# Two modulated layers with attention, recurrent-style and spatial-gating branches

A Trainium2 kernel in raw Bass, and a series of changes to it. Each change is traced through the code, then its result is given.

SP streams the modulation and projection weights in `STREAM` order through the three slots of `raw`; each load raises `raw_in[n % RAW]`, and a slot is refilled only when `ada_used` or `w_lo_ready` shows its last item consumed. Pool builds constants such as `ident` and `ones`, and PE transposes and multiplies into the PSUM tensors `acc` and `work`. ACT evacuates PSUM, evaluates the table functions and makes the high parts of the operands, while DVE makes the low parts with `minus` and does the normalisations and modulation. Every engine runs its own instruction stream, and the named semaphores are what order one engine's reads and writes against another's.

## The inputs

The reference program's inputs, by name, type and shape:

~~~text
x: float32 [1, 512, 1024]
c: float32 [1, 1024]
ln_g: float32 [2, 1024]
ada_w: float32 [2, 1024, 3072]
ada_b: float32 [2, 3072]
w_in: float32 [2, 1024, 3072]
w_out: float32 [2, 1024, 1024]
a_q_g: float32 [1, 64]
a_k_g: float32 [1, 64]
b_conv_w: float32 [1, 4, 512]
b_conv_b: float32 [1, 512]
b_wq: float32 [1, 128, 4, 4]
b_wk: float32 [1, 128, 4, 4]
b_wv: float32 [1, 128, 4, 4]
b_w_gates: float32 [1, 1536, 8]
b_b_gates: float32 [1, 8]
b_out_g: float32 [1, 512]
b_skip: float32 [1, 512]
c_ln_g: float32 [1, 1024]
c_ln_b: float32 [1, 1024]
c_ws: float32 [1, 8, 128, 128]
c_bs: float32 [1, 8, 128]
~~~

## The kernel

This version passes the check below. Parts that the changes do not touch are left out, as marked.

~~~python
from contextlib import ExitStack
import concourse.bass as bass
from concourse import mybir
F32 = mybir.dt.float32
F32R = mybir.dt.float32r
BF16 = mybir.dt.bfloat16
ALU = mybir.AluOpType
ACT = mybir.ActivationFunctionType
AX_X = mybir.AxisListType.X
P = 128
D = 1024
T = 512
KT = D // P
NT = T // P
CH = 512
KH = 4
AH = 8
DA = 64
MH = 4
VP = 130
NEG = -1e30
RAW = 3
SPLIT = 2
LNEXP = "natural_log_exp_and_others"
CHUNKS = [
# ... lines 26 to 34 left out
HALVES = [(c, kh) for c in range(len(CHUNKS)) for kh in CHUNKS[c][3]]
NHALF = len(HALVES)
ADA_FIRST = [(0, 2), (0, 3), (0, 0), (0, 1)]
ADA_LATER = [(0, 4), (0, 5), (1, 2), (1, 3), (1, 0), (1, 1), (1, 4), (1, 5)]
ADA = ADA_FIRST + ADA_LATER
GATE_ITEMS = [n for n, (_, cc) in enumerate(ADA) if cc >= 4]
MOD_ITEMS = [n for n, (_, cc) in enumerate(ADA) if cc < 4]
ADA_SLOT = {n: (2 * (n - 4), 1) for n in range(4, 12)} | {10: (13, 0), 11: (14, 1)}
ADA_USE_SLOT = {n: (s, g + 1) for n, (s, g) in ADA_SLOT.items()} | {10: (16, 2), 11: (17, 2)}
def plan_stream():
    stream = [("ada", n) for n in range(2 * len(ADA_FIRST))]
    stream.insert(4, ("w", 0))
    ada = 2 * len(ADA_FIRST)
    for w in range(1, NHALF):
        stream.append(("w", w))
        if w % 2 == 1 and ada < 2 * len(ADA):
            stream += [("ada", ada), ("ada", ada + 1)]
            ada += 2
    return stream
STREAM = plan_stream()
PLACE = {item: n for n, item in enumerate(STREAM)}
ROWS = {}
for _name, _rows in (("ada_b", 48), ("ln_g", 16), ("conv_w", 16), ("conv_b", 4), ("out_g", 4),
                     ("skip", 4), ("c_ln_g", 8), ("q_g", 1), ("k_g", 1)):
    ROWS[_name] = (sum(r for _, r in ROWS.values()), _rows)
NROWS = sum(r for _, r in ROWS.values())
UNITS = [(2 * p + e, i, e) for p in range(AH // 2) for i in range(NT) for e in range(2)]
NU = len(UNITS)
S_ORDER = (0, 1, 3, 2)
PAD = 256
def PT_ON_ACT(u):
    return UNITS[u][1] == 3
LAG = 2
ATT_SLOTS = {}
# ... lines 69 to 72 left out
YA_SPLIT = {8 * p + 11: p for p in range(3)} | {NU + LAG: 3}
Y_ORDER = (4, 5, 6, 7, 0, 1, 2, 3)
ATT_SLOTS[(12, 2)] = list(range(ATT_SLOTS[(12, 2)][0], NU + LAG + 1))
def build(nc, x, c, ln_g, ada_w, ada_b, w_in, w_out, a_q_g, a_k_g, b_conv_w, b_conv_b, b_wq, b_wk, b_wv,
          b_w_gates, b_b_gates, b_out_g, b_skip, c_ln_g, c_ln_b, c_ws, c_bs, out):
    with ExitStack() as ctx:
        def sb(name, shape, dt=F32):
            return ctx.enter_context(nc.sbuf_tensor(name, shape, dt))
        def sem(name):
            return ctx.enter_context(nc.semaphore(name))
        acc = [ctx.enter_context(nc.psum_tensor(f"acc{g}", [P, 512], F32)) for g in range(4)]
        work = [ctx.enter_context(nc.psum_tensor(f"work{g}", [P, 512], F32)) for g in range(4)]
# ... lines 85 to 138 left out
        bs_bc = gate_bc[:, :].rearrange("p (g t) -> p g t", g=8)
        expw = probs[:, :, :].rearrange("p a b -> p (a b)")
        xn = xc[:, :, :].rearrange("p (a b) t -> p a (b t)", a=2)
        gates_t = conv[:, 3, :]
        run = conv[0:4, 0:3, :].rearrange("p a t -> p (a t)").rearrange("p (b n) -> p b n", b=2)
        rows = probs[:, 2, 0:P]
        c_row = conv[0:KT, 0, 0:P]
        block_diag = wts[:, 512:640].rearrange("p (b o) -> p b o", o=4)
        wqkv = wts[:, 640:688].rearrange("p (m h o) -> p m h o", m=3, h=4)
        wg_pad = num[:, :, :].rearrange("p a b -> p (a b)")[:, 1040:1424].rearrange("p (b r) -> p b r", r=32)
        tmp = conv
        OFF = [0, 512, 896, 1152]
        def col(name, n, k=1):
            r = ROWS[name][0] + n
            return cols[:, r:r + k]
# ... lines 154 to 156 left out
        even_half_done, acc_ready = sem("even_half_done"), sem("acc_ready")
        acc_freed_act, acc_freed_dve = sem("acc_freed_act"), sem("acc_freed_dve")
        rows_in, x_in, small_in, ws_in, wg_in = (sem("rows_in"), [sem(f"x_in{t}") for t in range(NT)],
                                                 sem("small_in"), sem("ws_in"), sem("wg_in"))
        consts, pool_step, dve_step, act_step = sem("consts"), sem("pool_step"), sem("dve_step"), sem("act_step")
        wg_zero, pool_prep = sem("wg_zero"), sem("pool_prep")
        rows_t, cols_ready = sem("rows_t"), sem("cols_ready")
        c_in, c_psum, c_ready = sem("c_in"), sem("c_psum"), sem("c_ready")
        ss_ready, ln_ready, xn_ready = sem("ss_ready"), sem("ln_ready"), sem("xn_ready")
        var_ready = sem("var_ready")
        xt_psum, xt_evac = sem("xt_psum"), sem("xt_evac")
        wm_psum, wm_evac, sg_psum0, sg_ready = sem("wm_psum"), sem("wm_evac"), sem("sg_psum0"), sem("sg_ready")
        ada_evac, modc_psum, mod_ready = sem("ada_evac"), sem("modc_psum"), sem("mod_ready")
        gate_b_in, gate_psum, gate_ready = sem("gate_b_in"), sem("gate_psum"), sem("gate_ready")
        h_exact, h_hi, h_ready = sem("h_exact"), sem("h_hi"), sem("h_ready")
        conv_step, xc_ready = sem("conv_step"), sem("xc_ready")
        wvt_psum, wvt_ready, eff_psum, eff_ready = (sem("wvt_psum"), sem("wvt_ready"), sem("eff_psum"),
                                                    sem("eff_ready"))
        mv_psum, mv_evac, mqk_psum, mqk_evac = sem("mv_psum"), sem("mv_evac"), sem("mqk_psum"), sem("mqk_evac")
        skip_done = sem("skip_done")
        g_psum, g_evac, gt_psum, gt_abs, gt_ln, lf_ready = (sem("g_psum"), sem("g_evac"), sem("gt_psum"),
                                                            sem("gt_abs"), sem("gt_ln"), sem("lf_ready"))
# ... lines 179 to 210 left out
        def landed(eng, item):
            n = PLACE[item]
            eng.wait_ge(raw_in[n % RAW], 16 * (n // RAW + 1))
            return n % RAW
        def half_done(eng, w):
            if w % 2:
                eng.wait_ge(acc_ready, 4 * (w // 2) + 4)
            else:
                eng.wait_ge(even_half_done, w // 2 + 1)
        DVE_CHUNKS = [n for n, ch in enumerate(CHUNKS) if ch[5] in ("y0", "y1")]
        def acc_free(eng, chunk, g):
            before = sum(n < chunk for n in DVE_CHUNKS)
            if chunk in DVE_CHUNKS:
                eng.wait_ge(acc_freed_dve, 4 * before + g + 1)
            else:
                eng.wait_ge(acc_freed_act, 4 * (chunk - before) + g + 1)
        def what(w):
            return CHUNKS[HALVES[w][0]][5]
        block = ctx.enter_context(nc.Block())
        @block.sync
        def _(sp):
            for t in range(NT):
                sp.dma_start(xres[:, t, :], x_view[:, t, :]).then_inc(x_in[t], 16)
            for n, (kind, m) in enumerate(STREAM):
                if n >= RAW:
                    before = STREAM[n - RAW]
                    if before[0] == "ada":
                        sp.wait_ge(ada_used, before[1] + 1)
                    else:
                        sp.wait_ge(w_lo_ready, before[1] + 1)
                if kind == "ada":
                    layer, cc = ADA[m // 2]
                    src = ada_views[layer][:, KH * (m % 2):KH * (m % 2) + KH, CH * cc:CH * cc + CH]
                else:
                    chunk, kh = HALVES[m]
                    mat, layer, cc = CHUNKS[chunk][:3]
                    src = w_views[mat][layer][:, KH * kh:KH * kh + KH, CH * cc:CH * cc + CH]
                    if m == 15:
                        sp.wait_ge(s_psum, NU)
                        for t in range(NT):
                            sp.dma_start(xres[:, t, :], x_view[:, t, :]).then_inc(x_in[t], 16)
                sp.dma_start(raw[:, n % RAW, :, :], src).then_inc(raw_in[n % RAW], 16)
            for cc in range(2):
                for t in range(NT):
                    sp.wait_ge(out_ready, 4 * cc + t + 1)
                    sp.dma_start(out_view[:, t, CH * cc:CH * cc + CH],
                                 xres[:, t, CH * cc:CH * cc + CH]).then_inc(stored, 16)
            sp.wait_ge(stored, 16 * 8)
        @block.gpsimd
        def _(pool):
            count = [0]
            def link(ins):
                count[0] += 1
                ins.then_inc(pool_step, 1)
                pool.wait_ge(pool_step, count[0])
            link(pool.memset(ident[:], 0.0))
            pool.affine_select(out=ident[:], in_=ident[:], compare_op=ALU.not_equal, fill=1.0, base=0,
                               pattern=[[-1, P]], channel_multiplier=1).then_inc(consts, 1)
            link(pool.memset(c_pad[:], 0.0))
            pool.memset(ones[:], 1.0).then_inc(consts, 1)
            link(pool.memset(wg_pad, 0.0))
            pool.dma_start(wg_pad[:, :, 0:8], b_w_gates[0].rearrange("(b p) r -> p b r", p=P)).then_inc(wg_in, 16)
            pool.dma_start(ws_raw, c_ws[0].rearrange("g t s -> t g s")).then_inc(ws_in, 16)
            pool.dma_start(lnb_bc, c_ln_b[0:1, :].to_broadcast((P, D))).then_inc(small_in, 16)
            pool.dma_start(gate_bc[:, :], c_bs[0:1].rearrange("a g t -> a (g t)").to_broadcast((P, D))).then_inc(small_in, 16)
            pool.dma_start(bg_bc[:, :], b_b_gates[0:1, :].to_broadcast((P, 8))).then_inc(small_in, 16)
            for m, w in enumerate((b_wq, b_wk, b_wv)):
                pool.dma_start(wqkv[:, m, :, :],
                               w[0].rearrange("(h b) i o -> (b i) h o", h=4)).then_inc(small_in, 16)
            link(pool.memset(ident_bf[:], 0.0))
            pool.affine_select(out=ident_bf[:], in_=ident_bf[:], compare_op=ALU.not_equal, fill=1.0, base=0,
                               pattern=[[-1, P]], channel_multiplier=1).then_inc(consts, 1)
            link(pool.memset(causal_bf[:], 0.0))
            pool.affine_select(out=causal_bf[:], in_=causal_bf[:], compare_op=ALU.is_ge, fill=NEG, base=0,
                               pattern=[[-1, P]], channel_multiplier=1).then_inc(consts, 1)
            link(pool.memset(upper[:], 1.0))
            pool.affine_select(out=upper[:], in_=upper[:], compare_op=ALU.is_ge, fill=0.0, base=0,
                               pattern=[[1, P]], channel_multiplier=-1).then_inc(consts, 1)
            pool.wait_ge(ws_in, 16)
            pool.affine_select(out=ws_raw, in_=ws_raw, compare_op=ALU.is_ge, fill=0.0, base=0,
                               pattern=[[0, 8], [-1, P]], channel_multiplier=1).then_inc(pool_prep, 1)
            link(pool.memset(block_diag, 1.0))
            link(pool.affine_select(out=block_diag, in_=block_diag, compare_op=ALU.is_ge, fill=0.0, base=0,
# ... lines 294 to 307 left out
            pool.affine_select(out=head_sel[:], in_=head_sel[:], compare_op=ALU.not_equal, fill=1.0, base=0,
                               pattern=[[-1, MH], [0, P]], channel_multiplier=1).then_inc(pool_prep, 1)
            link(pool.memset(gate_sel[:], 0.0))
            for g in range(4):
# ... lines 312 to 316 left out
            def gate_bias(n):
                layer, cc = ADA[n]
                pool.wait_ge(ada_evac, n + 1)
                if n > GATE_ITEMS[0]:
                    pool.wait_ge(gate_b_in, 16 * GATE_ITEMS.index(n))
                pool.dma_start(ada_row[1:2, n % 2, :], ada_b[layer:layer + 1, CH * cc:CH * cc + CH]).then_inc(gate_b_in, 16)
            gate_bias(4)
            gate_bias(5)
            pool.wait_ge(xc_ready, MH)
            pool.memset(run[:, :, 0:PAD], 0.0).then_inc(pool_prep, 1)
            for h in range(MH):
                for n, s in enumerate(S_ORDER):
                    pool.wait_ge(wt_mult, NT * h + n + 1)
                    blk = wts[:, OFF[s]:OFF[s] + P]
                    pool.affine_select(out=blk, in_=blk, compare_op=ALU.is_ge, fill=0.0, base=0,
                                       pattern=[[1, P]], channel_multiplier=-1).then_inc(wt_ready, 1)
            pool.wait_ge(st_psum, 4 * MH)
            pool.wait_ge(wt_ready, NT * MH)
            for e in range(2):
                if e:
                    pool.wait_ge(qt_zero, 1)
                pool.memset(xres[64 - 64 * e:P - 64 * e, :, CH * e:CH * e + CH], 0.0).then_inc(qt_zero, 1)
            gate_bias(10)
            gate_bias(11)
        @block.tensor
        def _(pe):
            def group(w, g):
# ... lines 344 to 349 left out
                for i in range(KH):
# ... lines 351 to 353 left out
                    if name == "y0" and chunk == 6 and g == 0:
                        pe.wait_ge(y_ready, (k - KH if kh else k + KH) + 1)
                    if name == "cv" and chunk == 8 and i == 0 and kh == 0:
                        pe.wait_ge(h1_ready, g + 1)
# ... lines 358 to 371 left out
                elif g == 3:
                    last.then_inc(even_half_done, 1)
            def ada_pair(n, bank):
                for kh in range(2):
                    s = landed(pe, ("ada", 2 * n + kh))
                    for j in range(4):
                        last = pe.matmul(bank[32 * j:32 * j + 32, :], c_pad[:, KH * kh + j, :], raw[:, s, j, :],
                                         start=kh == 0, stop=kh == 1, tile_position=(0, 32 * j))
                        if j == 3 and kh == 0:
                            last.then_inc(ada_used, 1)
                last.then_inc(ada_used, 1)
            def mod_cols(n, bank):
                pe.wait_ge(ada_evac, n + 1)
                for q in range(4):
                    last = pe.matmul(bank[:, q:q + 1], ada_row[:, n % 2, P * q:P * q + P], ones[:, 0:1],
                                     start=True, stop=True)
                last.then_inc(modc_psum, 1)
            def gate_row(n, bank):
                pe.wait_ge(ada_evac, n + 1)
                pe.wait_ge(gate_b_in, 16 * (GATE_ITEMS.index(n) + 1))
                pe.matmul(bank[:, :], ones[:, :], ada_row[:, n % 2, :], start=True, stop=True).then_inc(gate_psum, 1)
            pe.wait_ge(consts, 2)
            pe.wait_ge(c_in, 16)
            pe.transpose(work[2][:, 0:KT], c_row, ident[0:KT, 0:KT]).then_inc(c_psum, 1)
            for t in range(NT):
                pe.wait_ge(xn_ready, t + 1)
                for hf in range(2):
                    n = 2 * t + hf
                    if n >= 4:
                        pe.wait_ge(xt_evac, n - 3)
                    for q in range(4):
                        k = 4 * hf + q
                        last = pe.transpose(acc[n % 4][:, P * q:P * q + P], xres[:, t, P * k:P * k + P], ident[:, :])
                    last.then_inc(xt_psum, 1)
            pe.wait_ge(rows_in, 16 * 11)
            pe.transpose(work[0][:, 0:NROWS], rows[0:NROWS, :], ident[0:NROWS, 0:NROWS]).then_inc(rows_t, 1)
            def first_mod(n):
                if n >= 2:
                    pe.wait_ge(mod_ready, n - 1)
                ada_pair(n, work[2 + n % 2])
                mod_cols(n, work[2 + n % 2])
            pe.wait_ge(c_ready, 1)
            first_mod(0)
            pe.wait_ge(pool_prep, 1)
            pe.wait_ge(cols_ready, 1)
            for hf in range(2):
                for q in range(4):
                    last = pe.transpose(work[hf][:, P * q:P * q + P], ws_raw[:, 4 * hf + q, :], ident[:, :])
                last.then_inc(wm_psum, 1)
            pe.wait_ge(small_in, 16 * 6)
            for g in range(8):
                pe.wait_ge(wm_evac, g // 4 + 1)
                pe.matmul(work[g // 4][:, P * (g % 4):P * (g % 4) + P], lnb_bc[:, P * g:P * g + P], wm[:, g, :],
                          start=True, stop=True).then_inc(sg_psum0, 1)
            for n in range(1, 4):
                first_mod(n)
            def wv_transposes():
                pe.wait_ge(consts, 5)
                pe.wait_ge(pool_prep, 2)
                pe.wait_ge(sg_ready, 2)
                for h in range(4):
                    last = pe.transpose(work[0][:, P * h:P * h + P], wbd[:, 2, h, :], ident[:, :])
                last.then_inc(wvt_psum, 1)
            def gate_eff():
                pe.wait_ge(wvt_ready, 1)
                pe.wait_ge(wg_in, 16)
                for h in range(4):
                    last = pe.matmul(work[1][:, 8 * h:8 * h + 8], wvt[:, h, :], wg_pad[:, 8 + h, 0:8],
                                     start=True, stop=True)
                last.then_inc(eff_psum, 1)
# ... lines 442 to 451 left out
            def m_qk(n):
                pe.wait_ge(mv_evac, 4)
                pe.wait_ge(xc_ready, n % 4 + 1)
                pe.wait_ge(pool_prep, 4)
                if n >= 3:
# ... lines 457 to 467 left out
            def gates_tokens():
                pe.wait_ge(g_evac, 1)
                pe.wait_ge(pool_prep, 8)
                for t in range(NT):
                    last = pe.matmul(work[1][:, 8 * t:8 * t + 8], gates_t[:, P * t:P * t + P], gate_sel[:, :],
                                     start=True, stop=True)
                last.then_inc(gt_psum, 1)
            def cumulate():
                pe.wait_ge(lf_ready, 1)
                pe.matmul(work[2][:, 0:16], upper[:, :], gt[:, 4, :], start=True, stop=False)
                pe.matmul(work[2][:, 0:16], ones[:, :], pre[:, :, :].rearrange("p t h -> p (t h)"), start=False,
                          stop=True).then_inc(cum_psum, 1)
            def a_rows():
                pe.wait_ge(a_ready, 1)
                for t in range(NT):
                    last = pe.transpose(work[0][0:4, P * t:P * t + P], gt[:, 6, 4 * t:4 * t + 4], ident[:, :])
                last.then_inc(at_psum, 1)
            def m_cols():
                pe.wait_ge(m_rows, 1)
                for t in range(NT):
                    last = pe.transpose(work[1][:, 4 * t:4 * t + 4], neg_m[0:4, P * t:P * t + P], ident[0:4, 0:4])
                last.then_inc(mc_psum, 1)
# ... lines 490 to 500 left out
            def m_scores2(h):
                pe.wait_ge(mexp, NT * (h + 1))
                pe.matmul(work[0][:, 0:256], mk[:, h, 256:384], mq[:, h, 256:T], start=True,
                          stop=True).then_inc(st_psum, 1)
# ... lines 505 to 515 left out
            def hb_transposes(h):
                if h == 0:
                    pe.wait_ge(hb_ready, 1)
                    pe.wait_ge(mod_ready, len(MOD_ITEMS))
                else:
                    pe.wait_ge(yb_part, h)
# ... lines 522 to 524 left out
            def qk_transposes(n):
# ... lines 526 to 536 left out
                for t in range(NT):
                    last = pe.transpose(work[n % 2][:, P * t:P * t + P], src[:, t, P * p:P * p + P], ident[:, :])
                last.then_inc(qt_psum if n < 4 else kt_psum, 1)
            def a_scores(u):
                h, i, e = UNITS[u]
# ... lines 542 to 574 left out
            def pt_done(eng, u):
                n = sum(PT_ON_ACT(v) for v in range(u + 1))
                if PT_ON_ACT(u):
                    eng.wait_ge(pt_act, n)
                else:
                    eng.wait_ge(pt_dve, u + 1 - n)
            def attention(u):
                if u < NU:
                    a_scores(u)
                if u >= LAG and (u - LAG) % 8 == 0 and u - LAG > 0:
                    a_values((u - LAG) // 8 - 1)
                if LAG <= u < NU + LAG:
                    p_transposes(u - LAG)
# ... lines 588 to 604 left out
            def at(slot, job):
                extra.setdefault(slot, []).append(job)
# ... lines 607 to 632 left out
            def ada_later(n):
                pe.wait_ge(*bank3_free[n])
                ada_pair(n, work[3])
            def ada_use(n):
                if n in MOD_ITEMS:
                    mod_cols(n, work[3])
                else:
                    if n >= 10:
                        pe.wait_ge(*((ada_evac, 12) if n == 10 else (gate_ready, 3)))
                    gate_row(n, work[3])
            for n in range(4, 12):
# ... lines 644 to 654 left out
        def _(act_e):
            count = [0]
            def link(ins):
                count[0] += 1
                ins.then_inc(act_step, 1)
                act_e.wait_ge(act_step, count[0])
            def copy(dst, src):
                return nc.scalar.activation(dst, src, ACT.Copy)
            def rsqrt(y, v, ready, n, done):
                act_e.wait_ge(ready, n)
                link(nc.scalar.activation(y, v, ACT.Ln))
                nc.scalar.activation(y, y, ACT.Exp, scale=-0.5).then_inc(done, 1)
            def split_hi(w):
                s = landed(act_e, ("w", w))
                if w >= SPLIT:
                    half_done(act_e, w - SPLIT)
                copy(w_hi[:, w % SPLIT, :, :], raw[:, s, :, :]).then_inc(w_hi_ready, 1)
            def ada_out(n):
                act_e.wait_ge(ada_used, 2 * n + 2)
                copy(ada_row[:, n % 2, :], work[2 + n % 2 if n < 4 else 3][:, :]).then_inc(ada_evac, 1)
            act_e.dma_start(c_row, c.rearrange("l (j f) -> (l j) f", f=P)).then_inc(c_in, 16)
            flat = [("ada_b", ada_b), ("ln_g", ln_g)]
            for name, a in flat:
                r, n = ROWS[name]
                act_e.dma_start(rows[r:r + n, :], a.rearrange("l (j f) -> (l j) f", f=P)).then_inc(rows_in, 16)
            for name, a in (("conv_w", b_conv_w[0]), ("conv_b", b_conv_b), ("out_g", b_out_g), ("skip", b_skip),
                            ("c_ln_g", c_ln_g)):
                r, n = ROWS[name]
                act_e.dma_start(rows[r:r + n, :], a.rearrange("l (j f) -> (l j) f", f=P)).then_inc(rows_in, 16)
            for name, a in (("q_g", a_q_g), ("k_g", a_k_g)):
                r = ROWS[name][0]
                for e in range(2):
                    act_e.dma_start(rows[r:r + 1, DA * e:DA * e + DA], a).then_inc(rows_in, 16)
            nc.scalar.preload_act_table_set("silu_and_others")
            act_e.wait_ge(c_psum, 1)
            nc.scalar.activation(c_pad[:, :, 0], work[2][:, 0:KT], ACT.Silu).then_inc(c_ready, 1)
            for t in range(NT):
                act_e.wait_ge(x_in[t], 16)
                nc.scalar.activation(act[:, 2 * t:2 * t + 2, :].rearrange("p a b -> p (a b)"), xres[:, t, :], ACT.Square,
                                     accum_out=rms[:, 0, t:t + 1]).then_inc(ss_ready, 1)
            nc.scalar.preload_act_table_set(LNEXP)
            rsqrt(rms[:, 2, 0:4], rms[:, 1, 0:4], var_ready, 1, ln_ready)
            for n in range(8):
                act_e.wait_ge(xt_psum, n + 1)
                t, hf = n // 2, n % 2
                copy(act[:, 4 * hf:4 * hf + 4, P * t:P * t + P],
                     acc[n % 4][:, :].rearrange("p (k q) -> p k q", k=4)).then_inc(xt_evac, 1)
            ada_out(0)
            for hf in range(2):
                act_e.wait_ge(wm_psum, hf + 1)
                copy(wm[:, 4 * hf:4 * hf + 4, :], work[hf][:, :].rearrange("p (k q) -> p k q", k=4)).then_inc(wm_evac, 1)
            for n in range(1, 4):
                if n == 2:
                    split_hi(0)
                ada_out(n)
            for k in range(KT):
                act_e.wait_ge(h_exact, k + 1)
                copy(act_hi[:, k, :], act[:, k, :]).then_inc(h_hi, 1)
            todo = {}
            def at(slot, job):
                todo.setdefault(slot, []).append(job)
            def acc_wait(w, g):
                act_e.wait_ge(acc_ready, 4 * (w // 2) + g + 1)
            def bx_out(g):
                acc_wait(1, g)
                copy(bx[:, g, 3:3 + T], acc[g][:, :]).then_inc(acc_freed_act, 1)
            def gate_act(w, g, k):
                acc_wait(w, g)
                nc.scalar.activation(act[:, k, :], acc[g][:, :], ACT.Silu).then_inc(acc_freed_act, 1)
            def mv_out(t):
                act_e.wait_ge(mv_psum, t + 1)
                if t == 0:
                    act_e.wait_ge(pool_prep, 7)
                copy(mvals[:, t, :, 0:P], work[t % 3][:, :].rearrange("p (h v) -> p h v", h=MH)).then_inc(mv_evac, 1)
            def xc_out(h):
                act_e.wait_ge(conv_step, 12 + h + 1)
                nc.scalar.activation(xc[:, h, :], conv[:, h, :], ACT.Silu).then_inc(xc_ready, 1)
            def mqk_out(n):
                act_e.wait_ge(mqk_psum, n + 1)
                copy((mq if n < 4 else mk)[:, n % 4, :], work[n % 3][:, :]).then_inc(mqk_evac, 1)
            def gates_out():
                act_e.wait_ge(g_psum, 1)
                copy(gates_t[:, :], work[0][:, :]).then_inc(g_evac, 1)
            def gates_log():
                nc.scalar.preload_act_table_set(LNEXP)
                act_e.wait_ge(gt_abs, 1)
                link(nc.scalar.activation(gt[:, 3, :], gt[:, 2, :], ACT.Exp, scale=-1.0))
                nc.scalar.activation(gt[:, 3, :], gt[:, 3, :], ACT.Ln, bias=1.0).then_inc(gt_ln, 1)
            def guard():
                act_e.wait_ge(mc_ready, 1)
                nc.scalar.activation(gt[:, 9, :], gt[:, 7, :], ACT.Exp).then_inc(guard_ready, 1)
            def m_exps(h):
                act_e.wait_ge(mb_psum, h + 1)
                for s in S_ORDER:
                    n = T - P * s
                    nc.scalar.activation(expw[:, OFF[s]:OFF[s] + n], work[0][:, P * s:T], ACT.Exp,
                                         bias=gt[:, 6, 4 * s + h:4 * s + h + 1]).then_inc(mexp, 1)
            def num_out(h):
                for a in range(2):
                    act_e.wait_ge(pv_psum, 2 * h + a + 1)
                    dst = num[:, :, :].rearrange("p (t h) v -> p t h v", t=NT)[:, 2 * a:2 * a + 2, h, 0:P + 1]
                    src = work[1 + a][:, :].rearrange("p (t v) -> p t v", t=2)[:, :, 0:P + 1]
                    copy(dst, src).then_inc(num_evac, 1)
            def qk_out(w, g, dst, evac):
                n = g + (4 if dst is k_raw else 0)
                acc_wait(w, g)
                copy(dst[:, g, :], acc[g][:, :]).then_inc(evac, 1)
                if n >= 2:
                    act_e.wait_ge(sq_used, n - 1)
                nc.scalar.activation(conv[:, n % 2, :], acc[g][:, :], ACT.Square).then_inc(acc_freed_act, 1)
            def v_out(g):
                acc_wait(11, g)
                copy(avals[:, g, :], acc[g][:, :]).then_inc(acc_freed_act, 1)
            def qt_out(p):
                act_e.wait_ge(qt_psum, p + 1)
                for e in range(2):
                    r = slice(64 * e, 64 * e + 64)
                    last = nc.scalar.activation(qt[r, 2 * p + e, :], work[p % 2][r, :], ACT.Copy,
                                                scale=col("q_g", 0)[r])
                last.then_inc(qt_ready, 1)
# ... lines 775 to 792 left out
            def y_hi_part(n):
                k = Y_ORDER[n]
                half_done(act_e, 11)
                act_e.wait_ge(y_exact, n + 1)
                copy(act_hi[:, k, :], act[:, k, :]).then_inc(y_hi, 1)
            def x1_square(t):
                act_e.wait_ge(x1_ready, t + 1)
                nc.scalar.activation(probs[:, :, :].rearrange("p a b -> p (a b)")[:, 0:D], xres[:, t, :], ACT.Square,
                                     accum_out=rms[:, 0, 4 + t:5 + t]).then_inc(ss1_ready, 1)
                rsqrt(rms[:, 2, 4 + t:5 + t], rms[:, 1, 4 + t:5 + t], var1_ready, t + 1, ln1_ready)
            def h1_hi_part(t):
                act_e.wait_ge(h1_exact, KT * (t + 1))
                copy(act_hi[:, :, P * t:P * t + P], act[:, :, P * t:P * t + P]).then_inc(h1_hi, 1)
            def gelu_v(w, g):
                cc = (w - 17) // 2
                acc_wait(w, g)
                nc.scalar.activation(vg[:, g, CH * cc:CH * cc + CH], acc[g][:, :],
                                     ACT.Gelu_apprx_tanh).then_inc(acc_freed_act, 1)
            def cv_rsqrt():
                nc.scalar.preload_act_table_set(LNEXP)
                rsqrt(rms[:, 2, 0:4], rms[:, 1, 0:4], cvar_ready, 1, cln_ready)
                nc.scalar.preload_act_table_set("gelu_apprx_tanh_and_others")
            def gelu_u(w, g):
                acc_wait(w, g)
                k = g + 4 * ((w - 21) // 2)
                nc.scalar.activation(act[:, k, :], acc[g][:, :], ACT.Gelu_apprx_tanh).then_inc(acc_freed_act, 1)
            def silu_z(w, g):
                n = g + 4 * ((w - 25) // 2)
                acc_wait(w, g)
                if n >= 4:
                    act_e.wait_ge(z1_exact, n - 3)
                nc.scalar.activation(tmp[:, n % 4, :], acc[g][:, :], ACT.Silu).then_inc(acc_freed_act, 1)
            def z1_hi_part(k):
                half_done(act_e, 27)
                act_e.wait_ge(z1_exact, k + 1)
                copy(act_hi[:, k, :], act[:, k, :]).then_inc(z1_hi, 1)
            for g in range(4):
                at((1, g), lambda g=g: bx_out(g))
# ... lines 831 to 889 left out
        def _(dve):
            v_e = nc.vector
            count = [0]
            def link(ins):
                count[0] += 1
                ins.then_inc(dve_step, 1)
                dve.wait_ge(dve_step, count[0])
            def refine(y, v, t):
                link(v_e.tensor_tensor(t, y, y, ALU.mult))
                link(v_e.tensor_tensor(t, t, v, ALU.mult))
                link(v_e.tensor_scalar(t, t, -0.5, 1.5, ALU.mult, ALU.add))
                link(v_e.tensor_tensor(y, y, t, ALU.mult))
            def minus(dst, whole, hi):
                return v_e.tensor_tensor(dst, whole, hi.bitcast(F32), ALU.subtract)
            def split_lo(w):
                dve.wait_ge(w_hi_ready, w + 1)
                s = landed(dve, ("w", w))
                minus(w_lo[:, w % SPLIT, :, :], raw[:, s, :, :], w_hi[:, w % SPLIT, :, :]).then_inc(w_lo_ready, 1)
            def mod_out(n):
                layer, cc = ADA[n]
                dve.wait_ge(modc_psum, MOD_ITEMS.index(n) + 1)
                dst = mod[:, layer, 4 * cc:4 * cc + 4]
                ins = v_e.tensor_tensor(dst, work[2 + n % 2 if n < 4 else 3][:, 0:4], col("ada_b", 24 * layer + 4 * cc, 4), ALU.add)
                if cc >= 2:
                    link(ins)
                    ins = v_e.scalar_tensor_tensor(out=gain[:, layer, 4 * cc - 8:4 * cc - 4], in0=dst, scalar=1.0,
                                                   in1=col("ln_g", 8 * layer + 4 * cc - 8, 4), op0=ALU.add,
                                                   op1=ALU.mult)
                ins.then_inc(mod_ready, 1)
            def gate_out(n):
                cc = ADA[n][1]
                dve.wait_ge(gate_psum, GATE_ITEMS.index(n) + 1)
                v_e.tensor_copy(gate_bc[:, CH * (cc - 4):CH * (cc - 3)], work[3][:, :]).then_inc(gate_ready, 1)
            dve.wait_ge(ss_ready, NT)
            v_e.tensor_scalar(rms[:, 1, 0:4], rms[:, 0, 0:4], 1.0 / D, 1e-6, ALU.mult, ALU.add).then_inc(var_ready, 1)
            dve.wait_ge(ln_ready, 1)
            refine(rms[:, 2, 0:4], rms[:, 1, 0:4], rms[:, 3, 0:4])
            for t in range(NT):
                v_e.tensor_scalar(xres[:, t, :], xres[:, t, :], rms[:, 2, t:t + 1], None, ALU.mult).then_inc(xn_ready, 1)
            dve.wait_ge(rows_t, 1)
            v_e.tensor_copy(cols[:, :], work[0][:, 0:NROWS]).then_inc(cols_ready, 1)
            dve.wait_ge(cols_ready, 1)
            mod_out(0)
            dve.wait_ge(small_in, 16 * 6)
            for a in range(2):
                dve.wait_ge(sg_psum0, 4 * a + 4)
                v_e.tensor_tensor(sg_add[:, 4 * a:4 * a + 4, :], work[a][:, :].rearrange("p (g t) -> p g t", g=4),
                                  bs_bc[:, 4 * a:4 * a + 4, :], ALU.add).then_inc(sg_ready, 1)
            for n in range(1, 4):
                if n == 3:
                    split_lo(0)
                mod_out(n)
            dve.wait_ge(mod_ready, 4)
            dve.wait_ge(xt_evac, 8)
            def h_part(k):
                v_e.tensor_scalar(act[:, k, :], act[:, k, :], gain[:, 0, k:k + 1], mod[:, 0, k:k + 1], ALU.mult,
                                  ALU.add).then_inc(h_exact, 1)
            def h_lo_part(k):
                dve.wait_ge(h_hi, k + 1)
                minus(act_lo[:, k, :], act[:, k, :], act_hi[:, k, :]).then_inc(h_ready, 1)
            h_part(0)
            h_part(1)
            for k in range(KT):
                if k + 2 < KT:
                    h_part(k + 2)
                h_lo_part(k)
            todo = {}
            def at(slot, job):
                todo.setdefault(slot, []).append(job)
            def wvt_out():
                dve.wait_ge(wvt_psum, 1)
                v_e.tensor_copy(wvt, work[0][:, :].rearrange("p (h c) -> p h c", h=4)).then_inc(wvt_ready, 1)
            def eff_out():
                dve.wait_ge(eff_psum, 1)
                v_e.tensor_copy(wg_pad[:, 8:12, 0:8],
                                work[1][:, 0:32].rearrange("p (h r) -> p h r", h=4)).then_inc(eff_ready, 1)
            def conv_tap(j, h):
# ... lines 967 to 971 left out
                else:
                    dve.wait_ge(conv_step, 4 * (j - 1) + h + 1)
                    ins = v_e.scalar_tensor_tensor(out=conv[:, h, :], in0=bx[:, h, j:j + T], scalar=w,
                                                   in1=conv[:, h, :], op0=ALU.mult, op1=ALU.add)
                ins.then_inc(conv_step, 1)
            def skip_part():
                dve.wait_ge(mqk_psum, 8)
                for h in range(MH):
                    last = v_e.tensor_scalar(xc[:, h, :], xc[:, h, :], col("skip", h), None, ALU.mult)
                last.then_inc(skip_done, 1)
# ... lines 982 to 991 left out
            def log_forget():
# ... lines 993 to 997 left out
                link(v_e.tensor_tensor(pre[:, 2, :], pre[:, 1, :], gt[:, 4, 4:8], ALU.add))
                v_e.tensor_tensor(pre[:, 3, :], pre[:, 2, :], gt[:, 4, 8:12], ALU.add).then_inc(lf_ready, 1)
            def a_cols():
                dve.wait_ge(cum_psum, 1)
                v_e.tensor_copy(gt[:, 5, :], work[2][:, 0:16])
                v_e.tensor_tensor(gt[:, 6, :], gt[:, 0, :], work[2][:, 0:16], ALU.subtract).then_inc(a_ready, 1)
# ... lines 1004 to 1013 left out
            def m_exponent():
                dve.wait_ge(mc_psum, 1)
                v_e.tensor_tensor(gt[:, 7, :], work[1][:, 0:16], gt[:, 5, :], ALU.subtract).then_inc(mc_ready, 1)
# ... lines 1017 to 1038 left out
            def square_sums(n):
                dve.wait_ge(acc_freed_act, 12 + n + 1)
                v_e.tensor_reduce(qs[:, 0, 8 * n:8 * n + 8], conv[:, n % 2, :].rearrange("p (h d) -> p h d", h=AH),
                                  AX_X, ALU.add).then_inc(sq_used, 1)
            def norms():
                dve.wait_ge(sq_used, 8)
                v_e.tensor_scalar(qs[:, 1, :], qs[:, 0, :], 1.0 / DA, 1e-6, ALU.mult, ALU.add).then_inc(qk_ss, 1)
                dve.wait_ge(guard_ready, 1)
                link(v_e.scalar_tensor_tensor(out=gt[:, 8, :], in0=num[:, :, P], scalar=-1.0, in1=num[:, :, P],
# ... lines 1048 to 1051 left out
                link(v_e.tensor_tensor(gt[:, 11, :], gt[:, 11, :], mv2[:, :, 1], ALU.mult))
                v_e.tensor_scalar(gt[:, 8, :], gt[:, 11, :], 1e-5, None, ALU.add).then_inc(mvar_ready, 1)
                dve.wait_ge(qk_ln, 1)
                refine(qs[:, 2, :], qs[:, 1, :], qs[:, 3, :])
# ... lines 1056 to 1068 left out
            def kt_out(p):
                dve.wait_ge(kt_psum, p + 1)
                v_e.tensor_scalar(kt[:, p, :], work[p % 2][:, :], col("k_g", 0), None, ALU.mult).then_inc(kt_ready, 1)
            def yb_out(h):
                dve.wait_ge(hbt_psum, h + 1)
                if h == 0:
                    dve.wait_ge(skip_done, 1)
                v_e.scalar_tensor_tensor(out=xc[:, h, :], in0=work[3][:, :], scalar=col("out_g", h), in1=xc[:, h, :],
                                         op0=ALU.mult, op1=ALU.add).then_inc(yb_part, 1)
                dve.wait_ge(yb_part, h + 1)
                dve.wait_ge(acc_freed_act, 12)
# ... lines 1080 to 1106 left out
            def ya_out(p):
                dve.wait_ge(o_psum, p + 1)
                v_e.tensor_tensor(act[:, p, :], work[3][:, :], act[:, p, :], ALU.mult).then_inc(y_exact, 1)
            def y_lo_part(n):
                k = Y_ORDER[n]
                dve.wait_ge(y_hi, n + 1)
                minus(act_lo[:, k, :], act[:, k, :], act_hi[:, k, :]).then_inc(y_ready, 1)
# ... lines 1114 to 1135 left out
            def h1_part(t):
                dve.wait_ge(h1_psum, t + 1)
                dve.wait_ge(mod_ready, 8)
                for k in range(KT):
                    v_e.tensor_scalar(act[:, k, P * t:P * t + P], work[k // 4][:, P * (k % 4):P * (k % 4) + P],
                                      gain[:, 1, k:k + 1], mod[:, 1, k:k + 1], ALU.mult, ALU.add).then_inc(h1_exact, 1)
            def h1_lo_part(t):
                dve.wait_ge(h1_hi, t + 1)
                cs = slice(P * t, P * t + P)
                minus(act_lo[:, :, cs], act[:, :, cs], act_hi[:, :, cs]).then_inc(h1_ready, 1)
# ... lines 1146 to 1169 left out
            def z_out(n):
                dve.wait_ge(acc_freed_act, 40 + n + 1)
                dve.wait_ge(us_ready, n + 1)
                v_e.tensor_tensor(act[:, n, :], act[:, n, :], tmp[:, n % 4, :], ALU.mult).then_inc(z1_exact, 1)
            def z1_lo_part(k):
                dve.wait_ge(z1_hi, k + 1)
                minus(act_lo[:, k, :], act[:, k, :], act_hi[:, k, :]).then_inc(z1_ready, 1)
# ... lines 1177 to 1242 left out
_INS = ["x", "c", "ln_g", "ada_w", "ada_b", "w_in", "w_out", "a_q_g", "a_k_g", "b_conv_w", "b_conv_b", "b_wq", "b_wk",
        "b_wv", "b_w_gates", "b_b_gates", "b_out_g", "b_skip", "c_ln_g", "c_ln_b", "c_ws", "c_bs"]
def kernel(**inputs):
# ... lines 1246 to 1251 left out
    for name in _INS:
        a = _np.ascontiguousarray(inputs[name])
        arrays[f"in_{name}_dram"] = a
        args.append(nc.dram_tensor(f"in_{name}_dram", a.shape, _mybir.dt.from_np(a.dtype), kind="ExternalInput").ap())
    args.append(nc.dram_tensor("out_0_dram", (1, T, D), _mybir.dt.float32, kind="ExternalOutput").ap())
# ... lines 1257 to 1260 left out
~~~

## The check

Each version is built for the chip and then run in the instruction-level simulator with its race detector on. The run must end, and the outputs must be finite and agree with the reference within bounds. A version can fail by a data race (a PSUM bank conflict among them), a semaphore race, a deadlock, NaN or inf, wrong values, a read of memory that it has not written, or a refusal by the build. The simulator fills memory that was never written with NaN and refuses most reads of bytes that still belong to an earlier tile.

## Change 1, to the kernel above

~~~diff
--- before.py
+++ after.py
@@ -229,8 +229,6 @@
         block = ctx.enter_context(nc.Block())
         @block.sync
         def _(sp):
-            for t in range(NT):
-                sp.dma_start(xres[:, t, :], x_view[:, t, :]).then_inc(x_in[t], 16)
             for n, (kind, m) in enumerate(STREAM):
                 if n >= RAW:
                     before = STREAM[n - RAW]
@@ -263,11 +261,6 @@
                 count[0] += 1
                 ins.then_inc(pool_step, 1)
                 pool.wait_ge(pool_step, count[0])
-            link(pool.memset(ident[:], 0.0))
-            pool.affine_select(out=ident[:], in_=ident[:], compare_op=ALU.not_equal, fill=1.0, base=0,
-                               pattern=[[-1, P]], channel_multiplier=1).then_inc(consts, 1)
-            link(pool.memset(c_pad[:], 0.0))
-            pool.memset(ones[:], 1.0).then_inc(consts, 1)
             link(pool.memset(wg_pad, 0.0))
             pool.dma_start(wg_pad[:, :, 0:8], b_w_gates[0].rearrange("(b p) r -> p b r", p=P)).then_inc(wg_in, 16)
             pool.dma_start(ws_raw, c_ws[0].rearrange("g t s -> t g s")).then_inc(ws_in, 16)
~~~

The change removes SP's opening loads of `x_view` into `xres` and Pool's setup of `ident`, `c_pad` and `ones`, with the `consts` increments that went with them. Two things are to be checked: whether `x_in[t]` reaches 16 before ACT's first read of `xres` needs it, and whether `consts` reaches every count PE waits for with `ident`, `c_pad` and `ones` written.

ACT waits `act_e.wait_ge(x_in[t], 16)` before each of its four opening Squares of `xres`. The loads of `xres` that SP still prints stand under `if m == 15:`, behind `sp.wait_ge(s_psum, NU)`, while PE's work past its first transpose needs `xn_ready`, which comes through DVE from those Squares. This place would stall, but ACT reaches it only after `act_e.wait_ge(c_psum, 1)`.

The `consts` increments printed after the change come from the selects into `ident_bf`, `causal_bf` and `upper`: three, against the waits for 2 and for 5. `pe.wait_ge(consts, 2)` therefore passes once `causal_bf` is done. `pe.wait_ge(c_in, 16)` passes too, since ACT issues the load of `c_row` first and waits for nothing.

PE then issues `pe.transpose(work[2][:, 0:KT], c_row, ident[0:KT, 0:KT])`. Pool's memsets and selects up to that second increment write `wg_pad`, `ident_bf` and `causal_bf`; the two writes of `ident` ahead of it were deleted. The count of 2 now vouches for other buffers. This transpose is what raises `c_psum`, so the read of unwritten `ident` is met before ACT's stall.

Verdict: it reads memory that it has not written, or goes out of bounds.

Result: the version read memory that it had not written, or went out of bounds.

~~~text
RuntimeError: Attempt to read data for sbuf tensor ident (id: 22) accessed memory that's uninitialized
~~~

## Change 2, to the kernel above

~~~diff
--- before.py
+++ after.py
@@ -43,9 +43,8 @@
 ADA_USE_SLOT = {n: (s, g + 1) for n, (s, g) in ADA_SLOT.items()} | {10: (16, 2), 11: (17, 2)}
 def plan_stream():
     stream = [("ada", n) for n in range(2 * len(ADA_FIRST))]
-    stream.insert(4, ("w", 0))
     ada = 2 * len(ADA_FIRST)
-    for w in range(1, NHALF):
+    for w in range(NHALF):
         stream.append(("w", w))
         if w % 2 == 1 and ada < 2 * len(ADA):
             stream += [("ada", ada), ("ada", ada + 1)]
@@ -393,6 +392,8 @@
             pe.wait_ge(consts, 2)
             pe.wait_ge(c_in, 16)
             pe.transpose(work[2][:, 0:KT], c_row, ident[0:KT, 0:KT]).then_inc(c_psum, 1)
+            pe.wait_ge(rows_in, 16 * 11)
+            pe.transpose(work[0][:, 0:NROWS], rows[0:NROWS, :], ident[0:NROWS, 0:NROWS]).then_inc(rows_t, 1)
             for t in range(NT):
                 pe.wait_ge(xn_ready, t + 1)
                 for hf in range(2):
@@ -403,15 +404,6 @@
                         k = 4 * hf + q
                         last = pe.transpose(acc[n % 4][:, P * q:P * q + P], xres[:, t, P * k:P * k + P], ident[:, :])
                     last.then_inc(xt_psum, 1)
-            pe.wait_ge(rows_in, 16 * 11)
-            pe.transpose(work[0][:, 0:NROWS], rows[0:NROWS, :], ident[0:NROWS, 0:NROWS]).then_inc(rows_t, 1)
-            def first_mod(n):
-                if n >= 2:
-                    pe.wait_ge(mod_ready, n - 1)
-                ada_pair(n, work[2 + n % 2])
-                mod_cols(n, work[2 + n % 2])
-            pe.wait_ge(c_ready, 1)
-            first_mod(0)
             pe.wait_ge(pool_prep, 1)
             pe.wait_ge(cols_ready, 1)
             for hf in range(2):
@@ -423,8 +415,12 @@
                 pe.wait_ge(wm_evac, g // 4 + 1)
                 pe.matmul(work[g // 4][:, P * (g % 4):P * (g % 4) + P], lnb_bc[:, P * g:P * g + P], wm[:, g, :],
                           start=True, stop=True).then_inc(sg_psum0, 1)
-            for n in range(1, 4):
-                first_mod(n)
+            pe.wait_ge(c_ready, 1)
+            for n in range(4):
+                if n >= 1:
+                    pe.wait_ge(mod_ready, n)
+                ada_pair(n, work[3])
+                mod_cols(n, work[3])
             def wv_transposes():
                 pe.wait_ge(consts, 5)
                 pe.wait_ge(pool_prep, 2)
@@ -671,7 +667,7 @@
                 copy(w_hi[:, w % SPLIT, :, :], raw[:, s, :, :]).then_inc(w_hi_ready, 1)
             def ada_out(n):
                 act_e.wait_ge(ada_used, 2 * n + 2)
-                copy(ada_row[:, n % 2, :], work[2 + n % 2 if n < 4 else 3][:, :]).then_inc(ada_evac, 1)
+                copy(ada_row[:, n % 2, :], work[3][:, :]).then_inc(ada_evac, 1)
             act_e.dma_start(c_row, c.rearrange("l (j f) -> (l j) f", f=P)).then_inc(c_in, 16)
             flat = [("ada_b", ada_b), ("ln_g", ln_g)]
             for name, a in flat:
@@ -699,11 +695,10 @@
                 t, hf = n // 2, n % 2
                 copy(act[:, 4 * hf:4 * hf + 4, P * t:P * t + P],
                      acc[n % 4][:, :].rearrange("p (k q) -> p k q", k=4)).then_inc(xt_evac, 1)
-            ada_out(0)
             for hf in range(2):
                 act_e.wait_ge(wm_psum, hf + 1)
                 copy(wm[:, 4 * hf:4 * hf + 4, :], work[hf][:, :].rearrange("p (k q) -> p k q", k=4)).then_inc(wm_evac, 1)
-            for n in range(1, 4):
+            for n in range(4):
                 if n == 2:
                     split_hi(0)
                 ada_out(n)
@@ -909,7 +904,7 @@
                 layer, cc = ADA[n]
                 dve.wait_ge(modc_psum, MOD_ITEMS.index(n) + 1)
                 dst = mod[:, layer, 4 * cc:4 * cc + 4]
-                ins = v_e.tensor_tensor(dst, work[2 + n % 2 if n < 4 else 3][:, 0:4], col("ada_b", 24 * layer + 4 * cc, 4), ALU.add)
+                ins = v_e.tensor_tensor(dst, work[3][:, 0:4], col("ada_b", 24 * layer + 4 * cc, 4), ALU.add)
                 if cc >= 2:
                     link(ins)
                     ins = v_e.scalar_tensor_tensor(out=gain[:, layer, 4 * cc - 8:4 * cc - 4], in0=dst, scalar=1.0,
@@ -920,22 +915,20 @@
                 cc = ADA[n][1]
                 dve.wait_ge(gate_psum, GATE_ITEMS.index(n) + 1)
                 v_e.tensor_copy(gate_bc[:, CH * (cc - 4):CH * (cc - 3)], work[3][:, :]).then_inc(gate_ready, 1)
+            dve.wait_ge(rows_t, 1)
+            v_e.tensor_copy(cols[:, :], work[0][:, 0:NROWS]).then_inc(cols_ready, 1)
             dve.wait_ge(ss_ready, NT)
             v_e.tensor_scalar(rms[:, 1, 0:4], rms[:, 0, 0:4], 1.0 / D, 1e-6, ALU.mult, ALU.add).then_inc(var_ready, 1)
             dve.wait_ge(ln_ready, 1)
             refine(rms[:, 2, 0:4], rms[:, 1, 0:4], rms[:, 3, 0:4])
             for t in range(NT):
                 v_e.tensor_scalar(xres[:, t, :], xres[:, t, :], rms[:, 2, t:t + 1], None, ALU.mult).then_inc(xn_ready, 1)
-            dve.wait_ge(rows_t, 1)
-            v_e.tensor_copy(cols[:, :], work[0][:, 0:NROWS]).then_inc(cols_ready, 1)
-            dve.wait_ge(cols_ready, 1)
-            mod_out(0)
             dve.wait_ge(small_in, 16 * 6)
             for a in range(2):
                 dve.wait_ge(sg_psum0, 4 * a + 4)
                 v_e.tensor_tensor(sg_add[:, 4 * a:4 * a + 4, :], work[a][:, :].rearrange("p (g t) -> p g t", g=4),
                                   bs_bc[:, 4 * a:4 * a + 4, :], ALU.add).then_inc(sg_ready, 1)
-            for n in range(1, 4):
+            for n in range(4):
                 if n == 3:
                     split_lo(0)
                 mod_out(n)
~~~

The change streams `("w", 0)` after the first eight ada items, runs all four early modulation items through `work[3]` after the `sg_psum0` matmuls, and transposes `rows` before `xres`. Two things are to be checked: whether the copy into `cols` is ordered before `mod_out` reads it, and whether `split_hi(0)`, placed before `ada_out(2)`, waits only on loads that can land without `ada_out(2)`.

DVE now starts with `dve.wait_ge(rows_t, 1)` and the copy into `cols`, which raises `cols_ready` to 1. DVE's own wait on `cols_ready` is gone. PE, however, passes `pe.wait_ge(cols_ready, 1)` ahead of the `ws_raw` transposes and issues `mod_cols(0, ...)` later. `mod_out(0)` waits for `modc_psum` at 1, which only follows that wait, so the copy has completed before `col("ada_b", ...)` is read.

`("w", 0)` is at place 8, slot 2, so `landed` waits for `raw_in[2]` at 48. SP issues that load once `STREAM[5]`, ada item 5, is used: `ada_used` at 6, the end of `ada_pair(2)`. That pair reads items 4 and 5, whose loads wait for `ada_used` at 2 and 3, and it waits for `mod_ready` at 2. The latter needs `mod_out(1)`, `mod_cols(1)` and `ada_out(1)`. `ada_out(1)` precedes `split_hi(0)` on ACT, and `mod_out(1)` precedes `split_lo(0)` on DVE.

`ada_out(2)` supplies none of this. Sharing `work[3]` holds as well, because pair n waits for `mod_ready` at n.

Verdict: it passes the check.

Result: the version passed the check.

## Change 3, on top of change 2

~~~diff
--- before.py
+++ after.py
@@ -53,7 +53,7 @@
 STREAM = plan_stream()
 PLACE = {item: n for n, item in enumerate(STREAM)}
 ROWS = {}
-for _name, _rows in (("ada_b", 48), ("ln_g", 16), ("conv_w", 16), ("conv_b", 4), ("out_g", 4),
+for _name, _rows in (("ada_b", 48), ("ln_g", 16), ("c", 8), ("conv_w", 16), ("conv_b", 4), ("out_g", 4),
                      ("skip", 4), ("c_ln_g", 8), ("q_g", 1), ("k_g", 1)):
     ROWS[_name] = (sum(r for _, r in ROWS.values()), _rows)
 NROWS = sum(r for _, r in ROWS.values())
@@ -141,7 +141,6 @@
         gates_t = conv[:, 3, :]
         run = conv[0:4, 0:3, :].rearrange("p a t -> p (a t)").rearrange("p (b n) -> p b n", b=2)
         rows = probs[:, 2, 0:P]
-        c_row = conv[0:KT, 0, 0:P]
         block_diag = wts[:, 512:640].rearrange("p (b o) -> p b o", o=4)
         wqkv = wts[:, 640:688].rearrange("p (m h o) -> p m h o", m=3, h=4)
         wg_pad = num[:, :, :].rearrange("p a b -> p (a b)")[:, 1040:1424].rearrange("p (b r) -> p b r", r=32)
@@ -159,8 +158,7 @@
                                                  sem("small_in"), sem("ws_in"), sem("wg_in"))
         consts, pool_step, dve_step, act_step = sem("consts"), sem("pool_step"), sem("dve_step"), sem("act_step")
         wg_zero, pool_prep = sem("wg_zero"), sem("pool_prep")
-        rows_t, cols_ready = sem("rows_t"), sem("cols_ready")
-        c_in, c_psum, c_ready = sem("c_in"), sem("c_psum"), sem("c_ready")
+        rows_t, cols_ready, c_ready = sem("rows_t"), sem("cols_ready"), sem("c_ready")
         ss_ready, ln_ready, xn_ready = sem("ss_ready"), sem("ln_ready"), sem("xn_ready")
         var_ready = sem("var_ready")
         xt_psum, xt_evac = sem("xt_psum"), sem("xt_evac")
@@ -228,8 +226,6 @@
         block = ctx.enter_context(nc.Block())
         @block.sync
         def _(sp):
-            for t in range(NT):
-                sp.dma_start(xres[:, t, :], x_view[:, t, :]).then_inc(x_in[t], 16)
             for n, (kind, m) in enumerate(STREAM):
                 if n >= RAW:
                     before = STREAM[n - RAW]
@@ -262,11 +258,6 @@
                 count[0] += 1
                 ins.then_inc(pool_step, 1)
                 pool.wait_ge(pool_step, count[0])
-            link(pool.memset(ident[:], 0.0))
-            pool.affine_select(out=ident[:], in_=ident[:], compare_op=ALU.not_equal, fill=1.0, base=0,
-                               pattern=[[-1, P]], channel_multiplier=1).then_inc(consts, 1)
-            link(pool.memset(c_pad[:], 0.0))
-            pool.memset(ones[:], 1.0).then_inc(consts, 1)
             link(pool.memset(wg_pad, 0.0))
             pool.dma_start(wg_pad[:, :, 0:8], b_w_gates[0].rearrange("(b p) r -> p b r", p=P)).then_inc(wg_in, 16)
             pool.dma_start(ws_raw, c_ws[0].rearrange("g t s -> t g s")).then_inc(ws_in, 16)
@@ -276,6 +267,11 @@
             for m, w in enumerate((b_wq, b_wk, b_wv)):
                 pool.dma_start(wqkv[:, m, :, :],
                                w[0].rearrange("(h b) i o -> (b i) h o", h=4)).then_inc(small_in, 16)
+            link(pool.memset(ident[:], 0.0))
+            pool.affine_select(out=ident[:], in_=ident[:], compare_op=ALU.not_equal, fill=1.0, base=0,
+                               pattern=[[-1, P]], channel_multiplier=1).then_inc(consts, 1)
+            link(pool.memset(c_pad[:], 0.0))
+            pool.memset(ones[:], 1.0).then_inc(consts, 1)
             link(pool.memset(ident_bf[:], 0.0))
             pool.affine_select(out=ident_bf[:], in_=ident_bf[:], compare_op=ALU.not_equal, fill=1.0, base=0,
                                pattern=[[-1, P]], channel_multiplier=1).then_inc(consts, 1)
@@ -389,10 +385,8 @@
                 pe.wait_ge(ada_evac, n + 1)
                 pe.wait_ge(gate_b_in, 16 * (GATE_ITEMS.index(n) + 1))
                 pe.matmul(bank[:, :], ones[:, :], ada_row[:, n % 2, :], start=True, stop=True).then_inc(gate_psum, 1)
+            pe.wait_ge(rows_in, 16 * 12)
             pe.wait_ge(consts, 2)
-            pe.wait_ge(c_in, 16)
-            pe.transpose(work[2][:, 0:KT], c_row, ident[0:KT, 0:KT]).then_inc(c_psum, 1)
-            pe.wait_ge(rows_in, 16 * 11)
             pe.transpose(work[0][:, 0:NROWS], rows[0:NROWS, :], ident[0:NROWS, 0:NROWS]).then_inc(rows_t, 1)
             for t in range(NT):
                 pe.wait_ge(xn_ready, t + 1)
@@ -668,8 +662,7 @@
             def ada_out(n):
                 act_e.wait_ge(ada_used, 2 * n + 2)
                 copy(ada_row[:, n % 2, :], work[3][:, :]).then_inc(ada_evac, 1)
-            act_e.dma_start(c_row, c.rearrange("l (j f) -> (l j) f", f=P)).then_inc(c_in, 16)
-            flat = [("ada_b", ada_b), ("ln_g", ln_g)]
+            flat = [("ada_b", ada_b), ("ln_g", ln_g), ("c", c)]
             for name, a in flat:
                 r, n = ROWS[name]
                 act_e.dma_start(rows[r:r + n, :], a.rearrange("l (j f) -> (l j) f", f=P)).then_inc(rows_in, 16)
@@ -681,13 +674,16 @@
                 r = ROWS[name][0]
                 for e in range(2):
                     act_e.dma_start(rows[r:r + 1, DA * e:DA * e + DA], a).then_inc(rows_in, 16)
+            for t in range(NT):
+                act_e.dma_start(xres[:, t, :], x_view[:, t, :]).then_inc(x_in[t], 16)
             nc.scalar.preload_act_table_set("silu_and_others")
-            act_e.wait_ge(c_psum, 1)
-            nc.scalar.activation(c_pad[:, :, 0], work[2][:, 0:KT], ACT.Silu).then_inc(c_ready, 1)
             for t in range(NT):
                 act_e.wait_ge(x_in[t], 16)
                 nc.scalar.activation(act[:, 2 * t:2 * t + 2, :].rearrange("p a b -> p (a b)"), xres[:, t, :], ACT.Square,
                                      accum_out=rms[:, 0, t:t + 1]).then_inc(ss_ready, 1)
+            act_e.wait_ge(cols_ready, 1)
+            act_e.wait_ge(consts, 2)
+            nc.scalar.activation(c_pad[:, :, 0], col("c", 0, 8), ACT.Silu).then_inc(c_ready, 1)
             nc.scalar.preload_act_table_set(LNEXP)
             rsqrt(rms[:, 2, 0:4], rms[:, 1, 0:4], var_ready, 1, ln_ready)
             for n in range(8):
@@ -699,9 +695,8 @@
                 act_e.wait_ge(wm_psum, hf + 1)
                 copy(wm[:, 4 * hf:4 * hf + 4, :], work[hf][:, :].rearrange("p (k q) -> p k q", k=4)).then_inc(wm_evac, 1)
             for n in range(4):
-                if n == 2:
-                    split_hi(0)
                 ada_out(n)
+            split_hi(0)
             for k in range(KT):
                 act_e.wait_ge(h_exact, k + 1)
                 copy(act_hi[:, k, :], act[:, k, :]).then_inc(h_hi, 1)
~~~

The change loads `c` as part of `rows`, computes `c_pad` from `cols`, issues the first `xres` loads from ACT, sets up `ident` later on Pool, and runs `split_hi(0)` after `ada_out(3)`. Two things are to be checked: whether `split_lo(0)`, still before `mod_out(3)`, waits on nothing that needs `mod_out(3)`, and whether the Silu into `c_pad` follows both the `cols` copy and the `c_pad` memset.

`split_lo(0)` waits for `w_hi_ready` at 1 and for `raw_in[2]` at 48, place 8 of the stream, which SP loads after `ada_used` reaches 6. `split_hi(0)` now follows `ada_out(3)`, which waits for `ada_used` at 8. That is the end of `ada_pair(3)`, behind `mod_ready` at 3. `mod_out(2)` gives the third count, and DVE issues it before `split_lo(0)`. `mod_out(3)` itself comes after, through `ada_evac` at 4 and `mod_cols(3)`, so the dependence runs one way.

`ROWS` gains eight rows for `c`, making 110 of 128. The row loads number 3 + 5 + 4 = 12, as `pe.wait_ge(rows_in, 16 * 12)` expects. PE's transpose then feeds DVE's first copy, which raises `cols_ready`.

ACT waits for that and for `consts` at 2 before the Silu. `link` holds Pool until the `c_pad` memset completes, and only then is the `ones` memset issued with the second increment, so the zeros precede the Silu. ACT's Squares ahead of these waits need only `x_in`, whose loads ACT has issued itself. PE reads `c_pad` after `c_ready`.

Verdict: it passes the check.

Result: the version passed the check.

## Change 4, on top of change 3

~~~diff
--- before.py
+++ after.py
@@ -166,7 +166,7 @@
         ada_evac, modc_psum, mod_ready = sem("ada_evac"), sem("modc_psum"), sem("mod_ready")
         gate_b_in, gate_psum, gate_ready = sem("gate_b_in"), sem("gate_psum"), sem("gate_ready")
         h_exact, h_hi, h_ready = sem("h_exact"), sem("h_hi"), sem("h_ready")
-        conv_step, xc_ready = sem("conv_step"), sem("xc_ready")
+        bx_ready, conv_step, xc_ready, z_ready = sem("bx_ready"), sem("conv_step"), sem("xc_ready"), sem("z_ready")
         wvt_psum, wvt_ready, eff_psum, eff_ready = (sem("wvt_psum"), sem("wvt_ready"), sem("eff_psum"),
                                                     sem("eff_ready"))
         mv_psum, mv_evac, mqk_psum, mqk_evac = sem("mv_psum"), sem("mv_evac"), sem("mqk_psum"), sem("mqk_evac")
@@ -924,8 +924,6 @@
                 v_e.tensor_tensor(sg_add[:, 4 * a:4 * a + 4, :], work[a][:, :].rearrange("p (g t) -> p g t", g=4),
                                   bs_bc[:, 4 * a:4 * a + 4, :], ALU.add).then_inc(sg_ready, 1)
             for n in range(4):
-                if n == 3:
-                    split_lo(0)
                 mod_out(n)
             dve.wait_ge(mod_ready, 4)
             dve.wait_ge(xt_evac, 8)
@@ -937,6 +935,7 @@
                 minus(act_lo[:, k, :], act[:, k, :], act_hi[:, k, :]).then_inc(h_ready, 1)
             h_part(0)
             h_part(1)
+            split_lo(0)
             for k in range(KT):
                 if k + 2 < KT:
                     h_part(k + 2)
~~~

The change moves DVE's `split_lo(0)` from before `mod_out(3)` to after `h_part(1)`, and declares two further semaphores, `bx_ready` and `z_ready`. Two things are to be checked: whether `w_hi_ready` reaches 1 without needing any `h_part` or `h_lo_part` that DVE issues after `split_lo(0)`, and whether `bx_ready` and `z_ready` can be allocated with no wait depending on them.

ACT issues `split_hi(0)` directly after `ada_out(3)` and ahead of its first `act_e.wait_ge(h_exact, k + 1)`. With w = 0 below `SPLIT` it skips `half_done` and needs only `raw_in[2]` at 48. `("w", 0)` is at place 8, loaded after `ada_used` reaches 6. `ada_out(3)` needs `ada_used` at 8, hence `mod_ready` at 3. None of these counts comes from an `h_part` or `h_lo_part`, so `w_hi_ready` reaches 1.

What now stands before `split_lo(0)` is clear too. `mod_out(3)` waits for `modc_psum` at 4, from `ada_evac` at 4. `h_part(0)` and `h_part(1)` need `mod_ready` at 4 and `xt_evac` at 8. The first load held by `w_lo_ready` at 1 is place 11, ada item 9, which belongs to pair 4 and not to the first four.

`bx_ready` and `z_ready` enter in one declaration, and code written without those names cannot wait on them. Two more semaphores make up for `c_in` and `c_psum`, which the printed kernel declares and the version it starts from does not, so the total equals the printed kernel's.

Verdict: it passes the check.

Result: the version passed the check.

## Change 5, on top of change 2

~~~diff
--- before.py
+++ after.py
@@ -43,8 +43,9 @@
 ADA_USE_SLOT = {n: (s, g + 1) for n, (s, g) in ADA_SLOT.items()} | {10: (16, 2), 11: (17, 2)}
 def plan_stream():
     stream = [("ada", n) for n in range(2 * len(ADA_FIRST))]
+    stream.insert(4, ("w", 0))
     ada = 2 * len(ADA_FIRST)
-    for w in range(NHALF):
+    for w in range(1, NHALF):
         stream.append(("w", w))
         if w % 2 == 1 and ada < 2 * len(ADA):
             stream += [("ada", ada), ("ada", ada + 1)]
~~~

The change puts `("w", 0)` back at position 4 of `STREAM`, among the first ada items, and starts the later loop of `plan_stream` at `w = 1`. Two things are to be checked: whether `w_lo_ready` reaches 1 without needing the ada item that reuses that `raw` slot, and whether each `raw_in` count that `landed` waits for matches the item then in the slot.

`("w", 0)` now has place 4, slot 1, and SP issues it once ada item 1 is used, at `ada_used` 2. The slot's next user is place 7, ada item 6, held by `sp.wait_ge(w_lo_ready, before[1] + 1)` at 1. `split_hi(0)` stands after `ada_out(1)` on ACT and needs only that load. `split_lo(0)` stands after `mod_out(2)` on DVE, which needs `ada_pair(2)`: items 4 and 5 at places 5 and 6, loaded at `ada_used` 3 and 4, both from `ada_pair(1)`.

Item 6 is read first by `ada_pair(3)`, which also waits for `mod_ready` at 3. So `w_lo_ready` reaches 1 first, then item 6 loads, then `mod_out(3)` can follow.

`PLACE` is built from the same `STREAM`. Slot 1 takes places 1, 4 and 7, so its counter passes 16, 32 and 48, and `landed` computes 16 * (4 // 3 + 1) = 32 for `("w", 0)` and 48 for item 6. Slot 2 gives 32 for item 4 and 48 for item 7; slot 0 gives 48 for item 5. A refill waits for the previous item's use, so each count names one item.

Verdict: it passes the check.

Result: the version passed the check.

## Change 6, on top of change 3

~~~diff
--- before.py
+++ after.py
@@ -226,6 +226,8 @@
         block = ctx.enter_context(nc.Block())
         @block.sync
         def _(sp):
+            for t in range(NT):
+                sp.dma_start(xres[:, t, :], x_view[:, t, :]).then_inc(x_in[t], 16)
             for n, (kind, m) in enumerate(STREAM):
                 if n >= RAW:
                     before = STREAM[n - RAW]
@@ -258,6 +260,11 @@
                 count[0] += 1
                 ins.then_inc(pool_step, 1)
                 pool.wait_ge(pool_step, count[0])
+            link(pool.memset(ident[:], 0.0))
+            pool.affine_select(out=ident[:], in_=ident[:], compare_op=ALU.not_equal, fill=1.0, base=0,
+                               pattern=[[-1, P]], channel_multiplier=1).then_inc(consts, 1)
+            link(pool.memset(c_pad[:], 0.0))
+            pool.memset(ones[:], 1.0).then_inc(consts, 1)
             link(pool.memset(wg_pad, 0.0))
             pool.dma_start(wg_pad[:, :, 0:8], b_w_gates[0].rearrange("(b p) r -> p b r", p=P)).then_inc(wg_in, 16)
             pool.dma_start(ws_raw, c_ws[0].rearrange("g t s -> t g s")).then_inc(ws_in, 16)
~~~

The change adds loads of `x_view` into `xres` at the start of SP and a setup of `ident`, `c_pad` and `ones` at the start of Pool, keeping the existing ones. Two things are to be checked: whether `x_in[t]` at 16 means no load is still writing `xres[:, t, :]`, and whether `consts` at 2 means `ident`, `c_pad` and `ones` are final.

SP now starts with `sp.dma_start(xres[:, t, :], x_view[:, t, :]).then_inc(x_in[t], 16)`, and ACT issues the same four loads after its twelve row loads. Both sets write the same bytes and raise the same `x_in[t]`, to 32 in all. ACT waits for no `x_in[t]` before issuing its own set, and the queues are different. The DMA page of the Trainium skill states that only a full completion count, waited for before the dependent DMA is issued, orders two DMAs.

ACT's write of `xres[:, 0, :]` is therefore unordered against SP's. On a chip this can do harm: 16 can be a mixture of both loads' increments, and a late load can overwrite rows that DVE has already scaled in place for `xn_ready`.

`consts` reaches 2 from Pool's new setup, after which the kept setup zeroes `ident` and `c_pad` again. The first use that this second fault can touch is PE's read of `ident`, and PE first waits for all twelve row loads to land. ACT issues its `xres` load straight after issuing the twelfth, so the two unordered writes of `xres` come first.

Verdict: it fails with a data race.

Result: the version failed with a data race.

~~~text
RaceCondition: Single-core race (core 0)
WRITE(xres) without proper synchronization with prior op WRITE(xres) that updates x_in0 to 16, but this WRITE only waited on x_in0 >= 0. Both are SDMA packets (numbered per (queue, engine) ring, over the whole run, in the order their producers registered them): prior is packets on HWDGE queue of SP (qSPDynamicHW) engines 0,1,2,3,4,5,6,7,8,9,10,11,12,13,14,15 (#0 on engine 0); current is packets on HWDGE queue of Activation (qActDynamicHW) engines 0,1,2,3,4,5,6,7,8,9,10,11,12,13,14,15 (#12 on engine 0): different DMA queues, and nothing but a waited semaphore orders packets across queues. Remed [cut]
[cut]
~~~

## Change 7, on top of change 3

~~~diff
--- before.py
+++ after.py
@@ -158,7 +158,8 @@
                                                  sem("small_in"), sem("ws_in"), sem("wg_in"))
         consts, pool_step, dve_step, act_step = sem("consts"), sem("pool_step"), sem("dve_step"), sem("act_step")
         wg_zero, pool_prep = sem("wg_zero"), sem("pool_prep")
-        rows_t, cols_ready, c_ready = sem("rows_t"), sem("cols_ready"), sem("c_ready")
+        rows_t, cols_ready = sem("rows_t"), sem("cols_ready")
+        c_in, c_psum, c_ready = sem("c_in"), sem("c_psum"), sem("c_ready")
         ss_ready, ln_ready, xn_ready = sem("ss_ready"), sem("ln_ready"), sem("xn_ready")
         var_ready = sem("var_ready")
         xt_psum, xt_evac = sem("xt_psum"), sem("xt_evac")
@@ -924,8 +925,6 @@
                 v_e.tensor_tensor(sg_add[:, 4 * a:4 * a + 4, :], work[a][:, :].rearrange("p (g t) -> p g t", g=4),
                                   bs_bc[:, 4 * a:4 * a + 4, :], ALU.add).then_inc(sg_ready, 1)
             for n in range(4):
-                if n == 3:
-                    split_lo(0)
                 mod_out(n)
             dve.wait_ge(mod_ready, 4)
             dve.wait_ge(xt_evac, 8)
@@ -937,6 +936,7 @@
                 minus(act_lo[:, k, :], act[:, k, :], act_hi[:, k, :]).then_inc(h_ready, 1)
             h_part(0)
             h_part(1)
+            split_lo(0)
             for k in range(KT):
                 if k + 2 < KT:
                     h_part(k + 2)
~~~

The change moves DVE's `split_lo(0)` from before `mod_out(3)` to after `h_part(1)`, and declares the semaphores `c_in` and `c_psum` beside `c_ready`. Two things are to be checked: whether `c_in` and `c_psum` can be allocated with no wait depending on them, and whether ACT can complete `split_hi(0)` without any `h_part` or `h_lo_part` that DVE issues after `split_lo(0)`.

The diff names `c_in` and `c_psum` in a single declaration. The version it starts from has no such names, so its lines cannot wait on them or increment them. The printed kernel declares the same pair beside `c_ready`, so the number of semaphores returns to the one that the printed kernel allocates.

`split_hi(0)` on ACT follows `ada_out(3)` and precedes the loop with `act_e.wait_ge(h_exact, k + 1)`. It needs `raw_in[2]` at 48 for place 8, which SP loads at `ada_used` 6, and since 0 is below `SPLIT` it makes no `half_done` wait. `ada_out(3)` needs `ada_used` at 8, so `ada_pair(3)` and `mod_ready` at 3, given by `mod_out(2)`. No `h_part` or `h_lo_part` enters.

DVE in turn gets to `split_lo(0)` through `mod_out(3)`, which needs `ada_evac` at 4, and through `h_part(0)` and `h_part(1)`, which need `mod_ready` at 4 and `xt_evac` at 8. The load that waits for `w_lo_ready` at 1 is ada item 9, place 11, outside the first four pairs. `h_lo_part(0)` then waits for `h_hi`, which ACT raises from `h_part(0)`.

Verdict: it passes the check.

Result: the version passed the check.
